# A change to a kernel

A Trainium2 kernel in raw Bass. Each change is traced through the code before it is run; then its result is given, and at the end why.

## The inputs

From the reference program:

~~~python
D_MODEL = 1024
BATCH = 1
SEQ = 256
DEPTH = 2
N_A = DEPTH // 2
N_B = DEPTH - N_A
HEAD_DIM = 64
MIX_WIDTH = D_MODEL
MEM_HEADS = 4
MEM_WIDTH = MEM_HEADS * HEAD_DIM
MEM_LEN = 256
CONV_CH = MIX_WIDTH - MEM_WIDTH
CONV_K = 3
NSA_HEADS = CONV_CH // HEAD_DIM
NSA_KV_GROUPS = 2
NSA_HPG = NSA_HEADS // NSA_KV_GROUPS
N_BRANCH = 3
NSA_Q_WIDTH = NSA_HEADS * HEAD_DIM
NSA_GATE_WIDTH = NSA_HEADS * N_BRANCH
CMP_LEN = 32
CMP_STRIDE = 16
CMP_HIDDEN = 256
SEL_BLOCK = 64
SEL_TOPK = 16
N_LOCAL_SEL = 2
WINDOW = 512
Q_BLOCK = 128
REL_BUCKETS = 32
REL_MAX_DIST = 1024
FF_DIM = 4 * D_MODEL
EPS = 1e-6
NEG = -1e30
FORCE_SCORE = 1e4
DEPTH_2 = 1
CHUNK = 64
NORM_EPS = 1e-6
RWKV_HEAD = 64
RWKV_WIDTH = D_MODEL
RWKV_HEADS = RWKV_WIDTH // RWKV_HEAD
DECAY_LORA = 64
AAA_LORA = 64
GATE_LORA = 128
RWKV_GN_EPS = 64e-5
RWKV_SPLITS = (RWKV_WIDTH, 2 * RWKV_WIDTH, 3 * RWKV_WIDTH, 3 * RWKV_WIDTH + DECAY_LORA, 3 * RWKV_WIDTH + DECAY_LORA + AAA_LORA)
SSD_WIDTH = 2 * D_MODEL
def setup_inputs(seed=0):
    out = dict(first_inputs(seed))
    for name, value in second_inputs(seed + 1).items():
        if name != "x":
            out[name + "_2"] = value
    return out
def setup_inputs(seed=0):
    import zlib
    import numpy as np
    out = dict(_drawn_inputs(seed))
    spreads = {}
    factors = {'b_q_gain': 5.214,
     'k_gain': 3.906,
     'mem_norm': 4.303,
     'mem_q_gain': 8.0,
     'mem_k_gain': 4.683,
     'b_gate_2': 3.558,
     'rwkv_w_decay_2': 4.713,
     'rwkv_k_k_2': 8.729,
     'rwkv_ln_g_2': 5.847,
     'rwkv_ln_b_2': 8.0,
     'ssd_norm_g_2': 3.428,
     'b_router_group_2': 38.469,
     'b_router_expert_2': 42.945,
     'cmp_pos': 2.811,
     'rwkv_r_k_2': 4.353,
     'ffn_norm_g_2': 4.361}
    for name, (base, spread) in spreads.items():
        noise = np.random.default_rng([zlib.crc32(name.encode()), seed]).standard_normal(out[name].shape)
        drawn = base * np.exp(spread * noise) if base else spread * noise
        out[name] = jnp.asarray(drawn.astype(out[name].dtype))
    for name, factor in factors.items():
        out[name] = (out[name] * factor).astype(out[name].dtype)
    return out
~~~

## The kernel

This version passes the check below. Parts that the changes do not touch are left out, as marked.

~~~python
from contextlib import ExitStack, contextmanager
import numpy as np
import concourse.bass as bass
from concourse import mybir
F32 = mybir.dt.float32
F32R = mybir.dt.float32r
BF16 = mybir.dt.bfloat16
I32 = mybir.dt.int32
ALU = mybir.AluOpType
ACT = mybir.ActivationFunctionType
AX = mybir.AxisListType
P = 128
S = 256
NT = S // P
D = 1024
KD = D // P
HD = 64
NEG = -1e30
EPS = 1e-6
# ... lines 20 to 34 left out
LORA = 64
CT = 64
CH = S // CT
R_COLS = 3 * RW + 2 * LORA + P
SW = 2048
SH = SW // HD
SG = 4
# ... lines 42 to 45 left out
NE, NG, EPG, DE = 32, 4, 8, 512
RING = 4
SLOTS = 64
FAR = 1024.0
UC = 512
# ... lines 51 to 88 left out
class Chain:
    def __init__(self, eng, sem):
        self.eng, self.sem, self.n = eng, sem, 0
# ... lines 92 to 94 left out
        self.eng.wait_ge(self.sem, self.n)
def three(pe, dst, left, right, start, stop):
    inside = not (start or stop)
# ... lines 98 to 103 stand in the diff
        self.src = []
        self.need = {}
        self.done = {}
        self.issued = 0
    def count(self):
        loads = [0] * RING
        for n, src in enumerate(self.src):
# ... lines 111 to 113 left out
    def view(self, n):
        _, kc, cols = self.src[n]
        return self.slots[:, n % RING, 0:kc * cols].rearrange("p (k c) -> p k c", k=kc)
# ... lines 117 to 120 left out
        src, kc, cols = self.src[n]
        before = [u for u in range(n - RING, -1, -RING) if self.src[u] is not None][:1]
        assert not before or before[0] < end
        if before and before[0] in self.done:
# ... lines 125 to 127 left out
    def prefetch(self, sp, end, ahead=0):
# ... lines 129 to 132 left out
def program(nc, a, out, at, dumps=()):
    with ExitStack() as ctx:
        seen = {}
        def sb(name, shape, dt=F32, on=None, side=None):
            seen[name] = seen.get(name, 0) + 1
            name = name if seen[name] == 1 else f"{name}_{seen[name]}"
            return (on or ctx).enter_context(nc.sbuf_tensor(name, shape, dt, side=side) if side
                                              else nc.sbuf_tensor(name, shape, dt))
        used, cooling = [], []
        def sem(name):
            used.append(nc.alloc_semaphore(name=f"{name}_{len(seen)}_{len(used)}"))
            return used[-1]
# ... lines 145 to 157 left out
        ps = ctx.enter_context(nc.psum_tensor("ps", [P, 8, 512], F32))
# ... lines 159 to 163 left out
        def c_(name):
            lo, hi = at[name]
            return const[:, lo:hi]
        ident = c_("ident")
# ... lines 168 to 176 left out
        stream = Stream(slots, [ctx.enter_context(nc.semaphore(f"weights_landed_{s}")) for s in range(RING)])
        unit = {}
# ... lines 179 to 186 left out
        def columns(w, c0, c1, rows=D):
# ... lines 188 to 225 left out
        def keep_warm(pe, n, bank=7):
            nought = c_("noughts").bitcast(BF16)
            for _ in range(n):
                pe.matmul(ps[:, bank], nought[:, 0:P], nought[:, 0:UC], start=True, stop=True)
        def stage(name, n_jobs, produce, consume, on_vector=lambda j: j % 2 == 0, uses=(), loads=(), ahead=0):
            full, free_v, free_a = sem(name + "_full"), sem(name + "_free_v"), sem(name + "_free_a")
# ... lines 232 to 236 left out
            with meeting() as block:
# ... lines 238 to 247 left out
                def _(dve):
                    chain = Chain(dve, chain_v)
                    for j in range(n_jobs):
                        if on_vector(j):
                            dve.wait_ge(full, j + 1)
                            consume(dve, j, bank(j), chain, True).then_inc(free_v, 1)
                @block.scalar
                def _(act):
                    chain = Chain(act, chain_a)
                    for j in range(n_jobs):
                        if not on_vector(j):
                            act.wait_ge(full, j + 1)
                            consume(act, j, bank(j), chain, False).then_inc(free_a, 1)
                @block.sync
                def _(sp):
                    for dst, src in loads:
                        sp.dma_start(dst, src).then_inc(loaded, 16)
                    if uses:
                        stream.prefetch(sp, max(dict(uses)) + 1, ahead)
# ... lines 267 to 273 stand in the diff
            followed, next_hi = sem(name + "_followed"), sem(name + "_next_hi")
            half_chunks = KD // 2
            n_banks = 8
# ... lines 277 to 290 left out
            with ExitStack() as on:
# ... lines 292 to 295 left out
                w_split = [sb(f"{name}_w_{part}", [P, depth, half_chunks * UC], F32R, on=on) for part in ("hi", "lo")]
                def piece(n):
# ... lines 298 to 300 left out
                    return raw, [p[:, n % depth, 0:half_chunks * cols].rearrange("p (k c) -> p k c", c=cols)
                                 for p in w_split]
                def steps(n):
# ... lines 304 to 310 stand in the diff
                                split_h(n, s)
                            split_w(n, s)
                    if own:
                        for g in range(depth, len(groups)):
                            split_h(g, slice(0, half_chunks))
                    for n in range(len(units)):
                        for p in (2 * n + depth, 2 * n + 1 + depth):
                            if p < n_pieces:
# ... lines 319 to 324 stand in the diff
                            for j in whole[0][n - 1] if n else ():
                                later(j)
                    if later:
                        for j in whole[0][-1]:
                            later(j)
                with meeting() as block:
# ... lines 331 to 335 left out
                    def _(pe):
                        keep_warm(pe, 8)
                        for n, (u, first_chunk, products) in enumerate(units):
                            for half in range(2):
                                _, w = piece(2 * n + half)
                                for step, (job, kind, c0, width, t, first, last) in \
# ... lines 342 to 347 left out
                                    if half == 0 and first and job >= n_banks:
                                        b = job - n_banks
                                        pe.wait_ge(free_v if on_vector(b) else free_a, nth(b))
                                    for k in range(step.start, step.stop):
# ... lines 352 to 358 left out
                                        else:
                                            mm = three(pe, bank(job)[:, 0:width],
                                                       [p[:, c, t * P:(t + 1) * P] for p in pair], wk,
                                                       start=begin, stop=end)
                                    if last and half == 1:
# ... lines 364 to 369 stand in the diff
                            keep_warm(pe, warm_after, quiet % n_banks)
                    @block.scalar
                    def _(act):
                        chain = Chain(act, chain_a)
                        def split_w(n, s):
                            u = units[n // 2][0]
                            act.wait_ge(stream.sems[u % RING], stream.need[u])
                            if n >= depth:
                                act.wait_ge(*whole[1][n - depth])
                            raw, w = piece(n)
                            act.activation(w[0][:, s, :], raw[:, s, :], ACT.Copy).then_inc(w_hi, 1)
                        def split_h(g, s):
                            c = slice(groups[g] + s.start, groups[g] + s.stop)
                            act.activation(pair[0][:, c, :], src[:, c, :], ACT.Copy).then_inc(h_hi, 1)
                        def empty(j):
                            if not on_vector(j):
                                act.wait_ge(full, j + 1)
                                consume(act, j, bank(j), chain, False).then_inc(free_a, 1)
                            if act_then:
                                act.wait_ge(free_v, nth(j))
                                act_then(act, j).then_inc(followed, 1)
                        def split_next():
                            w, raw, u = early
# ... lines 393 to 399 stand in the diff
                        def split_w(n, s):
                            dve.wait_ge(w_hi, after(n, s))
                            raw, w = piece(n)
                            dve.tensor_tensor(w[1][:, s, :], raw[:, s, :], w[0][:, s, :].bitcast(F32), ALU.subtract)\
                                .then_inc(w_lo, 1)
                        def split_h(g, s):
                            dve.wait_ge(h_hi, after(g, s))
                            c = slice(groups[g] + s.start, groups[g] + s.stop)
                            dve.tensor_tensor(pair[1][:, c, :], src[:, c, :], pair[0][:, c, :].bitcast(F32),
                                              ALU.subtract).then_inc(h_lo, 1)
                        def empty(j):
                            if on_vector(j):
                                dve.wait_ge(full, j + 1)
                                consume(dve, j, bank(j), chain, True).then_inc(free_v, 1)
                        def later(j):
                            dve.wait_ge(followed, j + 1)
                            dve_then(dve, j, chain)
                        def split_next():
                            w, raw, u = early
# ... lines 419 to 425 stand in the diff
                            sp.dma_start(dst, source).then_inc(loaded, 16)
                        for n, (u, _, _) in enumerate(units):
                            stream.done[u] = (w_lo, 2 * (n + 1) + 2)
                        stream.prefetch(sp, units[-1][0] + 1, ahead)
# ... lines 430 to 434 left out
        def token_products(u0, n_units, width=UC):
            return [(u0 + n, 0, [(n * NT + t, "token", 0, width, t, True, True) for t in range(NT)])
                    for n in range(n_units)]
        def copy(eng, vector, dst, src):
            return eng.tensor_copy(dst, src) if vector else eng.activation(dst, src, ACT.Copy)
        def feature_chunk(pe, u, c0, width, dst, src=None):
# ... lines 441 to 444 left out
        def token_tile(pe, u, c0, width, t, dst, src=None, first=True, last=True):
# ... lines 446 to 474 left out
        def col(name, i, n=1):
            tile, r = col_at[name]
            return cols[:, tile, r + i:r + i + n]
# ... lines 478 to 483 left out
        for name, _, n in gain_rows:
# ... lines 485 to 488 left out
        def gain(name, i=0, n=HD):
            lo = g_at[name][0] + i
            return gains[:, lo:lo + n]
        first = ctx.enter_context(ExitStack())
# ... lines 493 to 499 left out
        rows_landed = ctx.enter_context(nc.semaphore("rows_landed"))
# ... lines 501 to 706 left out
        def norm(name, src, outs, scaled=None, sync=None):
# ... lines 708 to 772 left out
            sums, means, roots, scale = (sem(f"{name}_{s}") for s in ("squares", "means", "roots", "scale"))
# ... lines 774 to 807 left out
        def attention(name, items, cat, cT=None):
# ... lines 809 to 819 left out
            with ExitStack() as on:
# ... lines 821 to 840 left out
                with meeting() as block:
# ... lines 842 to 853 left out
                        def turn(i):
                            it = items[i]
                            pe.wait_ge(scaled, i + 1)
                            if i:
                                pe.wait_ge(taken, i)
                            if it["kind"] == "c":
                                src = padded[:, it["t"]].rearrange("p h w -> p (h w)")
                                blocks = NH // 4
                            else:
                                src, blocks = packed(i), 8
                            for b in range(blocks):
                                mm = pe.transpose(turn_banks()[:, b * P:(b + 1) * P], src[:, b * P:(b + 1) * P], ident)
                            mm.then_inc(turned, 1)
# ... lines 867 to 891 left out
                    def _(dve):
                        chain = Chain(dve, chain_sem)
                        def maxima(i):
# ... lines 895 to 914 left out
                            for parity in range(2):
                                for k in range(it["per"] // 2):
                                    lo = k * 2 * it["keys"]
                                    last = dve.tensor_tensor(
# ... lines 919 to 963 left out
                    def _(act):
                        def exps(i):
# ... lines 966 to 974 left out
                            for s in range(2 * it["per"]):
                                lo = s * it["keys"]
# ... lines 977 to 980 left out
                                last = act.activation(packed(i)[:, lo:lo + it["keys"]], src, ACT.Exp,
                                                      bias=segments(top, i)[:, s:s + 1],
                                                      accum_out=segments(sums, i)[:, s:s + 1])
# ... lines 984 to 992 left out
                        def empty(i):
# ... lines 994 to 999 left out
                        for i in range(n + 2):
# ... lines 1001 to 1004 left out
                            if i >= 2:
                                empty(i - 2)
# ... lines 1007 to 1019 stand in the diff
                    mm = pe.transpose(bank[:, t * P:(t + 1) * P], src[:, t, j * P:(j + 1) * P], ident)
                return mm
            def consume(eng, j, bank, chain, vector):
                if scale is None:
# ... lines 1024 to 1028 left out
        def turn_into_pair(name, src, chunks, pair, scale=None):
            turned, led, left = sem(name + "_turned"), sem(name + "_hi"), sem(name + "_lo")
            with meeting() as block:
                @block.tensor
                def _(pe):
                    for c in range(chunks):
                        if c >= 8:
                            pe.wait_ge(left, c - 7)
# ... lines 1037 to 1040 left out
                def _(act):
                    for c in range(chunks):
                        act.wait_ge(turned, c + 1)
                        act.activation(pair[0][:, c, :], ps[:, c % 8, 0:S], ACT.Copy, scale=scale(c) if scale else 1.0)\
                            .then_inc(led, 1)
                @block.vector
                def _(dve):
                    for c in range(chunks):
                        dve.wait_ge(led, c + 1)
                        dve.scalar_tensor_tensor(pair[1][:, c, :], ps[:, c % 8, 0:S], scale(c) if scale else 1.0,
                                                 pair[0][:, c, :].bitcast(F32), ALU.mult, ALU.subtract)\
                            .then_inc(left, 1)
        def close_sums(pe, closed=None):
            nought = c_("noughts").bitcast(BF16)
            for b in range(4, 8):
                mm = pe.matmul(ps[:, b], nought[:, 0:P], nought[:, 0:UC], start=False, stop=True)
# ... lines 1057 to 1063 stand in the diff
            body = 2
            trips = n_units // RING
            pieces = 4
# ... lines 1067 to 1069 left out
            ups, rest, rect, squared, hid_hi, hid_lo, downs, closed, w_hi, w_lo = \
                (sem(f"mlp{layer}_{s}") for s in ("ups", "rest", "summed", "squared", "hid_hi", "hid_lo", "downs",
                                                  "closed", "w_hi", "w_lo"))
            nm = UC // P
            nb = nm // 2
            with ExitStack() as on:
                w_split = [(first, sb("mlp_w_" + part, [P, 2, KD * UC // 2], F32R, on=on))
                           for part, first in zip(("hi", "lo"), w_first)]
# ... lines 1078 to 1083 stand in the diff
                        return buf[0][:, j % SPLIT]
                    return buf[1][:, j % SPLIT - 2, :].rearrange("p (k c) -> p k c", k=2)
                def raw_piece(j):
                    kc = 4 if j % pieces < 2 else 2
                    return stream.view(u0 + j // 2)[:, (j % 2) * kc:(j % 2 + 1) * kc, :]
                def both(buf, b):
                    return buf[:, 2 * b:2 * b + 2, :].rearrange("p m s -> p (m s)")
                with meeting() as block:
# ... lines 1092 to 1097 stand in the diff
                        with pe.Fori(0, trips) as i:
# ... lines 1099 to 1117 stand in the diff
                                    pe.wait_ge(w_lo, i * (body * pieces) + (j + 1))
                                    pe.wait_ge(hid_lo, i * (body * nb) + (b * nb + half + 1))
                                    for k in range(2):
                                        f = 2 * half + k
                                        for t in range(NT):
                                            for h in range(2):
                                                mm = three(pe, acc(t, h), [p[:, f, t * P:(t + 1) * P] for p in hid],
                                                           [p[:, k, h * UC:(h + 1) * UC] for p in w],
                                                           start=False, stop=False)
                                    mm.then_inc(downs, 1)
                        close_sums(pe, closed)
                    @block.scalar
                    def _(act):
                        def split(i, j, free=None):
                            jj = j % (body * pieces)
                            u = u0 + jj // 2
# ... lines 1134 to 1138 left out
                            act.activation(piece_slot(w_split[0], jj), raw_piece(jj), ACT.Copy).then_inc(w_hi, 1)
                        def turn(i, b, last=False):
                            for m in range(nb):
                                done = i * (body * nb) + (b * nb + m + 1)
                                act.wait_ge(ups, done)
                                act.activation(rec[:, 2 * m:2 * m + 2, :], ps[:, 2 * m:2 * m + 2, S:], ACT.Copy)\
                                    .then_inc(rest, 1)
                                act.wait_ge(squared, done)
                                act.activation(both(hid[0], m), both(rec, m), ACT.Copy).then_inc(hid_hi, 1)
                            if not last:
                                j = (b + 1) * pieces
                                split(i, j)
                                split(i, j + 1)
# ... lines 1152 to 1159 stand in the diff
                        for b in range(body):
                            turn(trips - 1, b, last=b == body - 1)
                    @block.vector
                    def _(dve):
                        def split(i, j):
                            jj = j % (body * pieces)
                            dve.wait_ge(w_hi, i * (body * pieces) + (j + 1))
                            dve.tensor_tensor(piece_slot(w_split[1], jj), raw_piece(jj),
                                              piece_slot(w_split[0], jj).bitcast(F32), ALU.subtract).then_inc(w_lo, 1)
                        def turn(i, b, last=False):
                            for m in range(nb):
                                done = i * (body * nb) + (b * nb + m + 1)
                                dve.wait_ge(rest, done)
                                dve.tensor_tensor(rec[:, 2 * m:2 * m + 2, :], rec[:, 2 * m:2 * m + 2, :],
                                                  ps[:, 2 * m:2 * m + 2, 0:S], ALU.add).then_inc(rect, 1)
                                dve.wait_ge(rect, done)
                                dve.scalar_tensor_tensor(both(rec, m), both(rec, m), 0.0, both(rec, m), ALU.max, ALU.mult)\
                                    .then_inc(squared, 1)
                                dve.wait_ge(hid_hi, done)
                                dve.tensor_tensor(both(hid[1], m), both(rec, m), both(hid[0], m).bitcast(F32),
                                                  ALU.subtract).then_inc(hid_lo, 1)
                            if not last:
# ... lines 1182 to 1199 stand in the diff
                        with sp.Fori(0, trips - 1) as i:
                            for n in range(RING):
                                sp.wait_ge(w_lo, i * (body * pieces) + 2 * (n + 1))
                                sp.dma_start(stream.view(u0 + n), (up_v, down_v)[n % 2][i + 1, n // 2])\
# ... lines 1204 to 1208 left out
        def conv_layer(kn, first):
            with ExitStack() as on:
                nconv = CONV_CH // P
                cat = sb("cat", [P, KD, S], on=on)
# ... lines 1213 to 1225 left out
                units = [(u0 + n, 0, products[4 * n:4 * n + 4]) for n in range(5)]
# ... lines 1227 to 1242 left out
                def consume(eng, j, bank, chain, vector):
# ... lines 1244 to 1262 left out
                split_stage("a_in", units, consume, hT, on_vector=lambda j: j >= nconv, on_pool=query_roots,
                            ahead=RING - 1, warm_after=20)
                def turn(pe, j, bank):
                    of, pair = divmod(j, MW // P)
                    for t in range(NT):
                        src = (qn[:, t], kn[:, 1, t])[of]
                        mm = pe.transpose(bank[:, t * P:(t + 1) * P], src[:, pair * P:(pair + 1) * P], ident)
                    return mm
                stage("mem_turns", 2 * MW // P, turn, lambda eng, j, bank, chain, vector:
# ... lines 1272 to 1280 stand in the diff
                sq = sb("mq_sq", [P, NT, MW], on=on)
                st = sb("mq_st", [P, 2, NT, MH], on=on)
                head_norm(f"mq{layer}", [([heads(qn)], heads(q), heads(sq), st,
                                          gain("mem_q_gain", layer * HD), HD ** -0.5)], warm=12)
                turn_into(f"mq_turn{layer}", qn, MW // P, qT)
        def memory_item(layer, t, qT, chunk0, empty):
            rows = lambda parity: slice(parity * HD, (parity + 1) * HD)
            return dict(
# ... lines 1289 to 1294 left out
                empty=empty)
# ... lines 1296 to 1308 left out
        def shared_kv(sh, hkv, keys):
            with ExitStack() as on2:
# ... lines 1311 to 1323 left out
                def consume(eng, j, bank, chain, vector):
# ... lines 1325 to 1363 left out
                def turn(pe, j, bank):
                    for k in range(2):
                        mm = pe.transpose(bank[:, k * P:k * P + G * NC], hidden[:, j, k * P:(k + 1) * P],
                                          ident[0:G * NC, 0:G * NC])
                    return mm
# ... lines 1369 to 1386 left out
        def queries_and_keys(sh, keys, q, gates, mq, qT, mqT, dist):
# ... lines 1388 to 1400 left out
            with ExitStack() as on:
# ... lines 1402 to 1411 left out
                with meeting() as block:
# ... lines 1413 to 1508 left out
                    def _(dve):
# ... lines 1510 to 1515 left out
                        def scale(i, g, outs):
# ... lines 1517 to 1521 left out
                            for out_ in outs:
                                last = dve.tensor_tensor(out_, scaled, g.unsqueeze(1).unsqueeze(1).broadcast_to(shape),
# ... lines 1524 to 1548 left out
        def nsa_layer(sh, first, keys, held):
            with ExitStack() as on:
                cat = sb("cat", [P, KD, S], on=on)
# ... lines 1552 to 1574 left out
                for t in range(NT):
# ... lines 1576 to 1578 left out
                    for k0 in range(0, NH // 2, pairs):
# ... lines 1580 to 1594 left out
                        items.append(dict(
# ... lines 1596 to 1599 left out
                            bias=lambda parity, k, k0=k0, t=t, nk=nk:
                                dist[:, 2 * (k0 + k) + parity, falling(255 + t * P, nk)],
                            factors=[by_parity(gates[:, t, 2 * k0:2 * (k0 + pairs), 1:3])],
# ... lines 1603 to 1611 stand in the diff
                v = sb("rw_v", [P, RC, S], on=on)
                r = sb("rw_r", [P, RC, S], on=on)
                k = sb("rw_kraw", [P, RC, S], on=on)
                u0 = unit["rwkv"]
                w_da, w_g = by_a[:, 0, :], by_a[:, 1, :]
                with ExitStack() as on2:
                    shifted = sb("rw_shifted", [P, 2, S + 1], on=on2)
                    raw = lambda j: (r, k, v, lora)[j // RC][:, j % RC, :]
                    def consume(eng, j, bank, chain, vector):
# ... lines 1621 to 1646 left out
                turned, led = sem("ya_turned"), sem("ya_led")
# ... lines 1648 to 1670 left out
        def rwkv_prepare(on, lora, r, k, v, w_da, w_g, qr, bh, kh, kk, carry, bonus, gate):
# ... lines 1672 to 1694 left out
            with meeting() as block:
# ... lines 1696 to 1781 left out
                def _(dve):
# ... lines 1783 to 1809 left out
                    for h in range(2):
# ... lines 1811 to 1813 left out
                        last = dve.tensor_tensor(r_, r_, chunks(r, h), ALU.mult)
# ... lines 1815 to 1833 left out
        def rwkv_chunks(on, v, r, k, gate, bonus, qr, bh, kh, kk, carry):
# ... lines 1835 to 2000 left out
            with meeting() as block:
# ... lines 2002 to 2018 left out
                def _(dve):
                    chain = Chain(dve, work)
                    wide = lambda z: z.unsqueeze(2).broadcast_to([P, RC, HD])
                    def step(n, s, p):
# ... lines 2023 to 2028 left out
                        else:
# ... lines 2030 to 2032 left out
                            last = dve.tensor_tensor(by_head(states[:, (n + 1) % 2, p, :]), by_head(src),
# ... lines 2034 to 2110 left out
                            def unit_products(unit_n):
                                for n in (2 * unit_n, 2 * unit_n + 1):
                                    if n >= 6:
                                        pe.wait_ge(raw_out, 2 * (n - 5))
                                    _, w = piece(n)
                                    for i in range(2):
                                        for k in range(KD):
                                            if n == 0 and i == 0 and k in (0, KD // 2):
                                                pe.wait_ge(h_lo, 1 + k // (KD // 2))
                                                pe.wait_ge(w_lo, 1 + k // (KD // 2))
                                            elif n and i == 0 and k == 0:
                                                pe.wait_ge(w_lo, n + 2)
                                            mm = three(pe, chunk_bank(2 * n + i), [p[:, k, i * P:(i + 1) * P] for p in w],
                                                       [p[:, k, :] for p in h_pair], start=(k == 0), stop=(k == KD - 1))
                                    mm.then_inc(full, 1)
# ... lines 2126 to 2489 left out
        def project(name, u0, src, dst, parts=1, pair=None, depth=3, loads=()):
# ... lines 2491 to 2718 left out
                def view(n):
                    return slot(n).rearrange("p (k c) -> p k c", k=4 if n % 3 == 2 else KD)
# ... lines 2721 to 2841 left out
                        dve.tensor_copy(y_lo[:, :], c_("noughts")).then_inc(y_rest, 1)
                        dve.tensor_copy(spread[:, 1, :], c_("noughts")[:, 0:S]).then_inc(spread_ready, 1)
# ... lines 2844 to 2973 left out
        def final_norm(row, landed):
            with ExitStack() as on:
# ... lines 2976 to 2980 left out
                with meeting() as block:
# ... lines 2982 to 2992 left out
                    def _(dve):
                        dve.scalar_tensor_tensor(sq[:, 1, :], x[:, 1, :], 1.0 / D, x[:, 1, :], ALU.mult, ALU.mult,
                                                 accum_out=st[:, 0, 1:2]).then_inc(sums, 1)
# ... lines 2996 to 3001 left out
                    def _(pool):
                        pool.wait_ge(sums, NT)
# ... lines 3004 to 3014 stand in the diff
            with ExitStack() as opened:
                opening(sb("mem", [P, NT, D], on=opened), sb("rows", [P, 3, P], on=opened),
# ... lines 3017 to 3019 left out
            w_first = conv_layer(kn, ahead)
        block_mlp(0, w_first)
        ahead.close()
        with ExitStack() as on:
# ... lines 3024 to 3031 left out
            w_first = nsa_layer(sh, ahead, keys, held)
# ... lines 3033 to 3096 left out
~~~

## The check

Each version is built for the chip and then run in the instruction-level simulator with its race detector on. The run must end, and the outputs must be finite and agree with the reference within bounds. A version can fail by a data race, a semaphore race, a deadlock, NaN or inf, wrong values, a read of memory that it has not written, or a refusal by the build. The simulator fills memory that was never written with NaN and refuses most reads of bytes that still belong to an earlier tile. The race detector takes semaphore waits and drains, with what follows from them, as order. Queue order serves between TensorE's matmuls and transposes, except in the row-tile case below; on another engine it does not order a compute instruction's write after an earlier compute instruction's read, whatever the distance. It also counts as data races, when nothing orders them, two engines on one PSUM bank and 32-partition quadrant, reads included; two matmuls from different row tiles of one tiling mode into one bank and quadrant; and two Pool instructions in which different Q7 cores both read or both write the same 16 partitions, the cores being counted from each operand's start partition. A wait on an engine's compute instruction covers its earlier compute instructions. Most reads of SBUF or PSUM bytes last written under another tensor's name are refused, padding included.

## Change 1, to the kernel above

~~~diff
--- before.py
+++ after.py
@@ -98,6 +98,26 @@
     pe.matmul(dst, left[0], right[0], start=start, stop=False, skip_group_check=inside)
     pe.matmul(dst, left[0], right[1], start=False, stop=False, skip_group_check=inside)
     return pe.matmul(dst, left[1], right[0], start=False, stop=stop, skip_group_check=inside)
+class Turning:
+    def __init__(self, x, bank, ident, part, gain, turned, led, left):
+        self.x, self.bank, self.ident, self.part, self.gain = x, bank, ident, part, gain
+        self.turned, self.led, self.left = turned, led, left
+    def tensor(self, pe, x_ready=None):
+        if x_ready is not None:
+            pe.wait_ge(x_ready, NT)
+        for c in range(KD // 2):
+            for t in range(NT):
+                mm = pe.transpose(self.bank(c)[:, t * P:(t + 1) * P], self.x(t, c), self.ident)
+            mm.then_inc(self.turned, 1)
+    def scalar(self, act):
+        for c in range(KD // 2):
+            act.wait_ge(self.turned, c + 1)
+            act.activation(self.part[:, c, 0:S], self.bank(c), ACT.Copy, scale=self.gain(c)).then_inc(self.led, 1)
+    def vector(self, dve):
+        for c in range(KD // 2):
+            dve.wait_ge(self.led, c + 1)
+            dve.scalar_tensor_tensor(self.part[:, c, S:], self.bank(c), self.gain(c),
+                                     self.part[:, c, 0:S].bitcast(F32), ALU.mult, ALU.subtract).then_inc(self.left, 1)
 class Stream:
     def __init__(self, slots, sems):
         self.slots, self.sems = slots, sems
@@ -267,7 +287,7 @@
                     if loads:
                         sp.wait_ge(loaded, 16 * len(loads))
         def split_stage(name, units, consume, src, pair=None, depth=3, on_vector=lambda j: j % 2 == 0, loads=(),
-                        act_then=None, dve_then=None, on_pool=None, early=None, ahead=0, warm_after=0):
+                        act_then=None, dve_then=None, on_pool=None, early=None, ahead=0, warm_after=0, turning=None):
             full, used, free_v, free_a = (sem(f"{name}_{s}") for s in ("full", "used", "free_v", "free_a"))
             w_hi, w_lo, h_hi, h_lo = (sem(f"{name}_{s}") for s in ("w_hi", "w_lo", "h_hi", "h_lo"))
             chain_v, chain_a, loaded = sem(name + "_chain_v"), sem(name + "_chain_a"), sem(name + "_loaded")
@@ -304,7 +324,7 @@
                     return [slice(0, 1), slice(1, 2), slice(2, half_chunks)] if n == 0 else [slice(0, half_chunks)]
                 def after(n, s):
                     return n + 3 if s.stop == half_chunks else s.stop
-                def programme(split_w, split_h, empty, later=None, split_next=None):
+                def programme(split_w, split_h, empty, later=None, split_next=None, turn=None):
                     for n in range(min(depth, n_pieces)):
                         for s in steps(n):
                             if own and n < len(groups):
@@ -319,6 +339,8 @@
                                 split_w(p, slice(0, half_chunks))
                         if early and n == len(units) - 1:
                             split_next()
+                        if turn and n == len(units) - 1:
+                            turn()
                         for j in whole[0][n]:
                             empty(j)
                         if later:
@@ -364,6 +386,8 @@
                                         mm.then_inc(full, 1)
                                 if half == 0 or not products[-1][6]:
                                     mm.then_inc(used, 1)
+                                if turning and half == 0 and n == len(units) - 1:
+                                    turning.tensor(pe, free_v)
                         if warm_after:
                             quiet = max(0, n_full - n_banks)
                             pe.wait_ge(free_v if on_vector(quiet) else free_a, nth(quiet))
@@ -393,7 +417,8 @@
                             act.wait_ge(stream.sems[u % RING], stream.need[u])
                             for j in range(2):
                                 act.activation(w[0][:, j], raw(j), ACT.Copy).then_inc(next_hi, 1)
-                        programme(split_w, split_h, empty, split_next=split_next)
+                        programme(split_w, split_h, empty, split_next=split_next,
+                                  turn=turning and (lambda: turning.scalar(act)))
                     @block.vector
                     def _(dve):
                         chain = Chain(dve, chain_v)
@@ -419,7 +444,8 @@
                             for j in range(2):
                                 dve.wait_ge(next_hi, j + 1)
                                 dve.tensor_tensor(w[1][:, j], raw(j), w[0][:, j].bitcast(F32), ALU.subtract)
-                        programme(split_w, split_h, empty, later if dve_then else None, split_next)
+                        programme(split_w, split_h, empty, later if dve_then else None, split_next,
+                                  turning and (lambda: turning.vector(dve)))
                     @block.sync
                     def _(sp):
                         for dst, source in loads:
@@ -1007,13 +1033,21 @@
         def mlp_first(layer, on):
             u = unit[f"mlp{layer}"]
             w = [sb(f"mlp{layer}_w0_" + s, [P, 2, KD // 2, UC], F32R, on=on, side="right") for s in ("hi", "lo")]
-            return w, lambda j: stream.view(u)[:, j * KD // 2:(j + 1) * KD // 2, :], u
-        def add_projection(name, u0, src, early=None):
+            h_near = sb(f"mlp{layer}_h_near", [P, KD // 2, 2 * S], F32R, on=on, side="right")
+            return (w, lambda j: stream.view(u)[:, j * KD // 2:(j + 1) * KD // 2, :], u), h_near
+        def half_turning(name, layer, half, part, bank):
+            turned, led, left = (sem(f"{name}_{s}") for s in ("turned", "led", "left"))
+            c0 = half * KD // 2
+            return Turning(lambda t, c: x[:, t, (c0 + c) * P:(c0 + c + 1) * P], bank, ident, part,
+                           lambda c: col("mlp_norm", layer * KD + c0 + c), turned, led, left)
+        def add_projection(name, u0, src, early=None, layer=None, h_near=None):
             def consume(eng, j, bank, chain, vector):
                 half, t = divmod(j, NT)
                 dst = x[:, t, half * UC:(half + 1) * UC]
                 return eng.tensor_tensor(dst, dst, bank, ALU.add)
-            split_stage(name, token_products(u0, 2), consume, src, on_vector=lambda j: True, depth=2, early=early)
+            turning = h_near is not None and half_turning(name, layer, 0, h_near, lambda c: ps[:, 4 + c, 0:S])
+            split_stage(name, token_products(u0, 2), consume, src, on_vector=lambda j: True, depth=2, early=early,
+                        turning=turning)
         def turn_into(name, src, chunks, dst, dst0=0, scale=None):
             def produce(pe, j, bank):
                 for t in range(NT):
@@ -1057,7 +1091,7 @@
                 if closed is not None:
                     mm.then_inc(closed, 1)
             return mm
-        def mlp(layer, h_both, w_first):
+        def mlp(layer, h_near, h_far, w_first):
             u0 = unit[f"mlp{layer}"]
             assert u0 % RING == 0
             n_units = 2 * FF // UC
@@ -1078,6 +1112,12 @@
                 begun = sb("mlp_begun", [1, 2], on=on)
                 hid = [sb("mlp_hid_" + part, [P, nm, S], F32R, on=on) for part in ("hi", "lo")]
                 rec = sb("mlp_rec", [P, nm, S], on=on)
+                squares = sb("mlp_squares", [P, NT, D], on=on)
+                scale = sb("mlp_scale", [P, 2, NT], on=on)
+                summed, added, scale_made = (sem(f"mlp{layer}_{s}") for s in ("square_sums", "added", "scale_made"))
+                turning = half_turning(f"mlp{layer}", layer, 1, h_far,
+                                       lambda c: ps[:, 2 + c // 2, (c % 2) * S:(c % 2 + 1) * S])
+                h_part = lambda k: (h_near, h_far)[k // 4][:, k % 4, :]
                 acc = lambda t, h: ps[:, 4 + 2 * t + h]
                 def piece_slot(buf, j):
                     if j % SPLIT < 2:
@@ -1092,6 +1132,7 @@
                     @block.tensor
                     def _(pe):
                         nought = c_("noughts").bitcast(BF16)
+                        turning.tensor(pe)
                         for t in range(NT):
                             for h in range(2):
                                 pe.matmul(acc(t, h), nought[:, 0:P], nought[:, 0:UC], start=True, stop=False)
@@ -1099,19 +1140,21 @@
                             for b in range(body):
                                 w = [[piece_slot(p, b * pieces + half) for p in w_split] for half in range(2)]
                                 pe.wait_ge(w_lo, i * (body * pieces) + (b * pieces + 2))
-                                for m in range(nm):
-                                    for k in range(KD):
+                                for m0 in range(0, nm, 2):
+                                    for m, k in [(m0 + m, 4 * half + k) for half in range(2) for m in range(2)
+                                                 for k in range(4)]:
+                                        if k == 4 and m == m0 == 0:
+                                            pe.wait_ge(turning.left, KD // 2)
                                         hi, lo = (p[:, k % 4, m * P:(m + 1) * P] for p in w[k // 4])
                                         if k:
-                                            pe.matmul(ps[:, m, 0:S], lo, h_both[:, k, 0:S], start=False, stop=False,
+                                            pe.matmul(ps[:, m, 0:S], lo, h_part(k)[:, 0:S], start=False, stop=False,
                                                       skip_group_check=True)
-                                        mm = pe.matmul(ps[:, m], hi, h_both[:, k, :], start=(k == 0),
+                                        mm = pe.matmul(ps[:, m], hi, h_part(k), start=(k == 0),
                                                        stop=(k == KD - 1), skip_group_check=True)
                                         if not k:
-                                            pe.matmul(ps[:, m, 0:S], lo, h_both[:, k, 0:S], start=False, stop=False,
+                                            pe.matmul(ps[:, m, 0:S], lo, h_part(k)[:, 0:S], start=False, stop=False,
                                                       skip_group_check=True)
-                                    if m % 2:
-                                        mm.then_inc(ups, 1)
+                                    mm.then_inc(ups, 1)
                                 for half in range(2):
                                     j = b * pieces + 2 + half
                                     w = [piece_slot(p, j) for p in w_split]
@@ -1152,8 +1195,12 @@
                                 split(i, j + 2, (downs, i * (2 * body) + (2 * b + 1)))
                                 split(i, j + 3, (downs, i * (2 * body) + (2 * b + 2)))
                         act.activation(begun[:, 0:1], c_("noughts")[0:1, 0:1], ACT.Copy).then_inc(w_hi, 2)
+                        turning.scalar(act)
                         for j in range(2, SPLIT):
                             split(0, j)
+                        for t in range(NT):
+                            act.activation(squares[:, t, :], x[:, t, :], ACT.Square, scale=D ** -0.5,
+                                           accum_out=scale[:, 0, t:t + 1]).then_inc(summed, 1)
                         with act.Fori(0, trips - 1) as i:
                             for b in range(body):
                                 turn(i, b)
@@ -1182,18 +1229,24 @@
                                 for j in range((b + 1) * pieces, (b + 2) * pieces):
                                     split(i, j)
                         dve.tensor_copy(begun[:, 1:2], c_("noughts")[0:1, 0:1]).then_inc(w_lo, 2)
+                        turning.vector(dve)
                         for j in range(2, SPLIT):
                             split(0, j)
+                        dve.wait_ge(summed, NT)
+                        dve.tensor_scalar(scale[:, 0, :], scale[:, 0, :], EPS, None, ALU.add).then_inc(added, 1)
+                        dve.wait_ge(added, 1)
+                        dve.reciprocal(scale[:, 1, :], scale[:, 0, :]).then_inc(scale_made, 1)
                         with dve.Fori(0, trips - 1) as i:
                             for b in range(body):
                                 turn(i, b)
                         for b in range(body):
                             turn(trips - 1, b, last=b == body - 1)
+                        dve.wait_ge(scale_made, 1)
                         for t in range(NT):
                             for h in range(2):
                                 dve.wait_ge(closed, 2 * t + h + 1)
                                 part = x[:, t, h * UC:(h + 1) * UC]
-                                dve.tensor_tensor(part, part, acc(t, h), ALU.add)
+                                dve.scalar_tensor_tensor(part, acc(t, h), scale[:, 1, t:t + 1], part, ALU.mult, ALU.add)
                     @block.sync
                     def _(sp):
                         stream.prefetch(sp, u0)
@@ -1272,9 +1325,9 @@
                       copy(eng, vector, (qT[:, j] if j < 2 else mem_kT[:, 1, j - 2]), bank[:, 0:S]))
                 inner.close()
                 attention("mem_attn0", [memory_item(0, t, qT, nconv, [(1, 2, 4)]) for t in range(NT)], cat)
-                early = mlp_first(0, first)
-                add_projection("out0", unit["out0"], cat, early)
-                return early[0]
+                early, h_near = mlp_first(0, first)
+                add_projection("out0", unit["out0"], cat, early, 0, h_near)
+                return early[0], h_near
         def memory_queries(layer, q, qT):
             with ExitStack() as on:
                 qn = sb("mq_n", [P, NT, MW], on=on)
@@ -1603,9 +1656,9 @@
                             empty=[(0, 0, 4)] * (done == 4) + [(1, 0, 4)] * (done == NH // 2)))
                 attention("nsa", items, cat, cT)
                 inner.close()
-                early = mlp_first(1, first)
-                add_projection("out1", unit["out1"], cat, early)
-                return early[0]
+                early, h_near = mlp_first(1, first)
+                add_projection("out1", unit["out1"], cat, early, 1, h_near)
+                return early[0], h_near
         def rwkv(by_a):
             with ExitStack() as on:
                 lora = sb("rw_lora", [P, 2, S], on=on)
@@ -3004,11 +3057,10 @@
                         pool.tensor_scalar(st[:, 0, :], st[:, 0, :], EPS, None, ALU.add).then_inc(sums, 1)
                         pool.wait_ge(sums, NT + 1)
                         pool.tensor_tensor(st[:, 1, :], st[:, 0, :], c_("minus_half")[:, 0:NT], ALU.pow).then_inc(rooted, 1)
-        def block_mlp(layer, w_first):
+        def block_mlp(layer, first):
+            w_first, h_near = first
             with ExitStack() as on:
-                h_both = sb("mlp_h", [P, KD, 2 * S], F32R, on=on)
-                norm(f"mlp{layer}_norm", x, [("mlp_norm", layer * KD, [h_both[:, :, 0:S], h_both[:, :, S:]])])
-                mlp(layer, h_both, w_first)
+                mlp(layer, h_near, sb("mlp_h_far", [P, KD // 2, 2 * S], F32R, on=on), w_first)
         ahead = ctx.enter_context(ExitStack())
         with ExitStack() as on:
             kn = sb("mem_kn", [P, 2, NT, MW], on=on)
~~~

### Trace

1. The diff, hunk by hunk.
 - New class `Turning`: PE transposes of `x` into `bank(c)`, an ACT Copy with gain into `part[:, c, 0:S]`, a DVE residual into `part[:, c, S:]`; semaphores `turned`, `led`, `left`.
 - `split_stage` gains `turning`; `programme` gains `turn`, called at the last unit before its `empty` calls.
 - PE calls `turning.tensor(pe, free_v)` after half 0 of the last unit; ACT and DVE pass lambdas.
 - `mlp_first` allocates `h_near` ([P, 4, 512] F32R, 8 KiB per partition, right side); new `half_turning`; `add_projection` turns half 0 into `ps[:, 4 + c, 0:S]`.
 - `mlp` takes `h_near` and `h_far`; new `squares` and `scale`; its turning uses `ps[:, 2 + c // 2, (c % 2) * S:(c % 2 + 1) * S]`.
 - The up-product loop runs in pairs of m, half by half, with a wait on `turning.left`.
 - ACT adds the turning and Square sums; DVE adds the turning, the reciprocal and a scaled final add.
 - `conv_layer`, `nsa_layer` and `block_mlp` pass `h_near`; `norm` over x is dropped.

2. Is the dropped norm replaced in value? Before, h = x·gain/root. Now h = x·gain, and the hidden is `max(u, 0) * u`, homogeneous of degree two in u. A positive per-token factor s on h comes out as s², which is 1/(mean + EPS). ACT computes Square of x·D^-0.5, summed over 1024 columns, which is the mean; DVE adds EPS and takes the reciprocal. Tokens lie on the partitions of `acc(t, h)`, so `scale[:, 1, t:t + 1]` is the right scalar. The values hold.

3. Can the turning in `add_projection` deadlock? There are two units and four pieces, depth 2. PE runs pieces 0 and 1 (jobs 0 and 1, x columns 0:512), then piece 2, then `pe.wait_ge(x_ready, NT)`, that is `free_v >= 2`. DVE's n = 0 trip splits pieces 2 and 3, then empties jobs 0 and 1. Piece 3 reuses slot 1 and needs only PE's already issued work on piece 1. So `free_v` reaches 2 before DVE's own `turn()` at n = 1, and PE proceeds. ACT waits `turned`, DVE waits `led`; jobs 2 and 3 are emptied afterwards. No cycle appears in the printed lines.

4. Do its accesses collide? `Turning.x` for half 0 reads columns c·128, c = 0..3, inside 0:512, which jobs 0 and 1 finished. DVE's later adds write columns 512:1024. The banks are 4, 5, 6, 7, one per c. Job banks come from `bank(j)`, whose definition is left out; the printed `n_banks = 8` and four jobs fit banks 0..3. PE writes bank 5 while ACT reads bank 4, and DVE reads bank 4 only after `led >= 1`; ACT has then moved to bank 5. Each bank is handed PE → ACT → DVE by a semaphore. This half closes.

5. Operands: `activation` with a [P, 1] scale from PSUM to SBUF, and `scalar_tensor_tensor` with one PSUM tensor, a pointer scalar and one SBUF tensor; the forms already stand in `turn_into_pair`, and the PSUM limit of one tensor input per VectorE instruction is kept. `part` has 2·S columns, so `S:` is 256 wide and matches the bank view. Legal.

6. The half in `mlp` uses another bank map. By hand: c = 0 → bank 2, columns 0:256; c = 1 → bank 2, columns 256:512; c = 2 → bank 3, 0:256; c = 3 → bank 3, 256:512. Two chunks share each bank. What orders them? PE calls `turning.tensor(pe)` with `x_ready` None, so no wait at all: it issues t = 0, 1 for c = 0 with `mm.then_inc(self.turned, 1)`, then at once c = 1.
 ACT runs `act.wait_ge(self.turned, c + 1)`: with c = 0 it passes at `turned = 1` and reads bank 2, columns 0:256. PE's transposes for c = 1 write bank 2, columns 256:512, all 128 partitions. No wait by PE follows ACT's read, and ACT's wait covers only c = 0. The two are unordered on one bank and all four quadrants.

7. Does anything else order that pair? ACT's earlier instruction there is the `begun` copy, which waits on nothing of PE's c = 1. PE's first later waits are `w_lo` and `turning.left`, both behind all eight transposes. The columns are disjoint, but the Trainium skill's PSUM page states that a collision goes by bank and quadrant, disjoint columns included, and that the hardware does not arbitrate. So this does not close.

8. A second pair of the same kind: DVE, after `led >= 1`, reads bank 2 columns 0:256 for c = 0, while ACT, after `turned >= 2`, reads bank 2 columns 256:512 for c = 1. ACT does not wait on `left`. Two readers of one bank count as well. Bank 3 repeats both pairs with c = 2 and 3.

9. The up-products: for m0 = 0 the order is (0, k 0..3), (1, k 0..3), (0, k 4..7), (1, k 4..7). Banks 0 and 1 are not turning banks. At m = 0, k = 4 PE waits `left >= 4`, before any read of `h_far` and before m0 = 2 writes banks 2 and 3. One `ups` increment per pair keeps the old count of two per `b`. The accumulators in banks 4..7 were released by the previous block's end. All of this closes.

10. Scale and x: `summed >= 2` precedes DVE's in-place add, `added` precedes the reciprocal, `scale_made` precedes its use. ACT's reads of x come before `summed`, PE's before `left`; both precede the final x writes. `squares` and `scale` are written before use.

11. Space: `h_near` plus `h_far` equals the old `h_both`; `squares` adds 8 KiB in `mlp`, and `h_near` adds 8 KiB during the projection. The total cannot be formed from the printed lines; it remains a small chance of a refusal.

12. Weighing: the unordered PE write against ACT read on bank 2 arises in the first MLP on every schedule, since no semaphore stands between them. The ACT and DVE reads follow behind it. The forecast is a data race by a PSUM bank conflict.

Verdict before the run: it fails with a data race (chance of passing: 4 in 100).

### Result

The version failed with a data race.

~~~text
PsumBankConflict: PSUM bank conflict (core 0): Activation READ(ps) and the earlier PE WRITE(ps) both use PSUM bank 2, partitions 0-31, and nothing orders them: the earlier instruction is PE instruction #752 and engine Activation is only synchronized with PE instructions through #750.
Prior Instruction I-1546 :  PE Matmult out=[dt.float32@ps_set+1408:[[4096, 128], [1, 128]]] in=[dt.float32@const_set:[[2544, 128], [1, 128]], dt.float32@x_set+1664:[[2048, 128], [1, 128]]] start_tensor_calc=True stop_tensor_calc=True is_transpose=True tile_size=(128, 128) tile_position=(0, 0)  update:S[mlp0_turned_53_13]++1
Current Instruction I-1830 : ACT Activation wait:S[mlp0_turned_53_13]>=1 out=[dt.float32r@mlp_h_far_set:[[2048, 128], [1, 256]]] in=[dt.float32@ps_set+1024:[[4096, 128], [1, 256]], 0, dt.float32@cols_set+36:[[384, 128], [1, 1]], 0] func=ActivationFunctionType.Copy  update:S[mlp0_led_53_14]++1
~~~

## Trying a fix

Step 6 found it: I-1546 (PE #752, ps_set+1408) is the t = 1 transpose of c = 1, and I-1830 is ACT's c = 0 read at ps_set+1024, ordered only through #750. Repair: one bank per live chunk, refilled after `left`, which also closes step 8's pairs.

~~~diff
--- before.py
+++ after.py
@@ -103,8 +103,10 @@
         self.x, self.bank, self.ident, self.part, self.gain = x, bank, ident, part, gain
         self.turned, self.led, self.left = turned, led, left
-    def tensor(self, pe, x_ready=None):
+    def tensor(self, pe, x_ready=None, banks=KD // 2):
         if x_ready is not None:
             pe.wait_ge(x_ready, NT)
         for c in range(KD // 2):
+            if c >= banks:
+                pe.wait_ge(self.left, c + 1 - banks)
             for t in range(NT):
                 mm = pe.transpose(self.bank(c)[:, t * P:(t + 1) * P], self.x(t, c), self.ident)
@@ -1117,5 +1119,5 @@
                 summed, added, scale_made = (sem(f"mlp{layer}_{s}") for s in ("square_sums", "added", "scale_made"))
                 turning = half_turning(f"mlp{layer}", layer, 1, h_far,
-                                       lambda c: ps[:, 2 + c // 2, (c % 2) * S:(c % 2 + 1) * S])
+                                       lambda c: ps[:, 2 + c % 2, 0:S])
                 h_part = lambda k: (h_near, h_far)[k // 4][:, k % 4, :]
                 acc = lambda t, h: ps[:, 4 + 2 * t + h]
@@ -1133,5 +1135,5 @@
                     def _(pe):
                         nought = c_("noughts").bitcast(BF16)
-                        turning.tensor(pe)
+                        turning.tensor(pe, banks=2)
                         for t in range(NT):
                             for h in range(2):
~~~

Chunks alternate between banks 2 and 3. PE refills one only after `left` reaches 1 or 2, and each `left` follows DVE's read and, through `led`, ACT's. Neither ACT nor DVE waits on later PE work there, so no cycle arises. The projection keeps four banks and no added wait. Space and semaphore counts are unchanged. What remains is a later fault or value slip that the race hid, such as in the regrouped up-products or deferred scale; both recount clean. Chance of passing: 88 in 100.

The patched version passed the check.

The run confirms the cause and the patch in the simulator; the patched version was not run on a chip. The patch cures the fault: a bank is rewritten only after `left`, which follows both reads of it. It gives up PE's free run through the four chunks: chunks 2 and 3 wait for DVE on chunks 0 and 1, and the zeroing matmuls and first up-products queue behind them. Another mend, not run, would turn the four chunks in banks 0 to 3, one each, and have PE wait for all four counts of `turning.left` before the first up-product, which writes bank 0.

## Why change 1 failed

The deciding rule is the checker's: two engines on one PSUM bank and quadrant need an order between them, whatever the columns and even if both only read. The Trainium skill's PSUM page says the same of silicon. Before the change, `norm` ran as a call of its own ahead of `mlp`, so no turning of `x` stood inside the MLP's block.

On a chip, by that page, accesses that overlap in time raise `PSUM_COLLISION`, and a colliding read mostly returns wrong data; the hardware does not arbitrate. How often they overlap here was not run.

The trace in hindsight. Step 6 decided it: it ran the bank map by hand, and the message shows the very pair it found. Step 7 rightly refused the disjoint columns as a defence. Step 8's pair, ACT against DVE in one bank, was not reported. The patched version lacks it: `led` orders the two within a chunk, and ACT's read of the next chunk in that bank follows `left` through PE's wait and `turned`. The first result settles the space doubt of step 11, because the program was built and ran. Steps 3 and 4 rested partly on left-out lines (`whole`, `bank`), and so did step 9's release of banks 4..7 by the block's end; the passing run bears them out for this check.

To carry over. When a change packs two pipelined PSUM results into one bank and quadrant, check that accesses by different engines are ordered, since disjoint columns do not separate them. Either the producer waits for the first result's readers before it writes the second, or the readers wait until both are written; readers on different engines need an order between them too. When banks are reused in turn, take that wait from a semaphore that follows every reader, and check that no reader waits on work that stands behind it.
